# A change to a kernel

A Trainium2 kernel in Tile. Each change is traced through the code before it is run; then its result is given, and at the end why.

## The inputs

From the reference program:

~~~python
D_MODEL = 1024
BATCH = 1
SEQ = 256
DEPTH = 1
CHUNK = 64
N_MEM = 256
N_BRANCH = 4
MIX_W = D_MODEL // 2
CONV_WIDTH = 31
GLA_H = 4
GLA_DK = MIX_W // (2 * GLA_H)
GLA_DV = MIX_W // GLA_H
GLA_LOWRANK = 16
GLA_TAU = 16.0
SB_DH = 64
SB_H = MIX_W // SB_DH
SB_BLOCK = 128
LRU_BLOCKS = 8
LRU_BW = MIX_W // LRU_BLOCKS
LRU_CONV = 4
LRU_C = 8.0
MEM_H = 4
MEM_DH = D_MODEL // MEM_H
N_EXPERTS = 32
TOP_K = 4
MOE_FF = D_MODEL
SWIGLU_LIMIT = 7.0
SWIGLU_ALPHA = 1.702
MOE_BLOCK = 128
LN_EPS = 1e-5
DEEPNORM_ALPHA = (2 * DEPTH) ** 0.25
DEEPNORM_BETA = (8 * DEPTH) ** -0.25
IN_SIZES = (MIX_W, MIX_W,
            GLA_H * GLA_DK, GLA_H * GLA_DK, GLA_H * GLA_DV, GLA_H * GLA_DV, GLA_LOWRANK,
            SB_H * SB_DH, SB_H * SB_DH, SB_H * SB_DH,
            MIX_W, MIX_W,
            N_BRANCH * D_MODEL)
IN_COLS = sum(IN_SIZES)
SPLIT_POINTS = tuple(int(v) for v in np.cumsum(IN_SIZES)[:-1])
kernel_name = "hybrid_streaming_encoder_deepnorm_moe"
~~~

The reference program's inputs, by name, type and shape:

~~~text
x: float32 [1, 256, 1024]
mem: float32 [1, 256, 1024]
ln0_g: float32 [1024]
ln0_b: float32 [1024]
w_in: float32 [1, 1024, 9232]
b_in: float32 [1, 9232]
conv_a_w: float32 [1, 31, 512]
conv_a_b: float32 [1, 512]
ln_a_g: float32 [1, 512]
ln_a_b: float32 [1, 512]
gla_wa2: float32 [1, 16, 256]
gla_ba: float32 [1, 256]
gla_norm_g: float32 [1, 128]
conv_d_w: float32 [1, 4, 512]
conv_d_b: float32 [1, 512]
lru_wa: float32 [1, 8, 64, 64]
lru_ba: float32 [1, 512]
lru_wx: float32 [1, 8, 64, 64]
lru_bx: float32 [1, 512]
lru_lambda: float32 [1, 512]
w_branch: float32 [1, 4, 512, 1024]
w_out: float32 [1, 1024, 1024]
b_out: float32 [1, 1024]
ln1_g: float32 [1, 1024]
ln1_b: float32 [1, 1024]
ca_wq: float32 [1, 1024, 1024]
ca_wk: float32 [1, 1024, 1024]
ca_wv: float32 [1, 1024, 1024]
ca_wo: float32 [1, 1024, 1024]
ln2_g: float32 [1, 1024]
ln2_b: float32 [1, 1024]
router_w: float32 [1, 1024, 32]
router_b: float32 [1, 32]
moe_w1: float32 [1, 32, 1024, 2048]
moe_b1: float32 [1, 32, 2048]
moe_w2: float32 [1, 32, 1024, 1024]
moe_b2: float32 [1, 32, 1024]
ln3_g: float32 [1, 1024]
ln3_b: float32 [1, 1024]
~~~

## The kernel

This version passes the check below. Parts that the changes do not touch are left out, as marked.

~~~python
from contextlib import ExitStack
import concourse.bass as bass
import concourse.tile as tile
from concourse import mybir
from concourse._compat import with_exitstack
F32 = mybir.dt.float32
F32R = mybir.dt.float32r
BF16 = mybir.dt.bfloat16
I32 = mybir.dt.int32
AF = mybir.ActivationFunctionType
ALU = mybir.AluOpType
AX = mybir.AxisListType
ET = mybir.EngineType
PSUM = bass.MemoryType.PSUM
P = 128
D = 1024
T = 256
NT = 2
KD = 8
NE = 32
CAP = 64
NWT = 17
NEARLY = 4
POOL_PART = 4
EPS = 1e-5
ALPHA = 2.0 ** 0.25
GATE_ALPHA = 1.702
LIMIT = 7.0
NEG = -1.0e30
BIG = 1024.0
_COLS = {}
# ... lines 32 to 37 left out
NCOL = _n
@with_exitstack
def hybrid_layer_kernel(ctx: ExitStack, tc: tile.TileContext, t, dbg=None):
    nc = tc.nc
    V, A, G, PE, S = nc.vector, nc.scalar, nc.gpsimd, nc.tensor, nc.sync
    ctx.enter_context(tc.manual_schedule())
    def dump(name, ap):
        if dbg and name in dbg:
            S.dma_start(dbg[name], ap)
    xrow = t["x"].rearrange("b (n p) d -> p (b n) d", p=P)
    cp = ctx.enter_context(tc.tile_pool(name="consts", bufs=1))
    slots = {}
    def open_ring(names, **kw):
        pool = ctx.enter_context(tc.tile_pool(name="ring_" + names[0], bufs=1, reuse_waits="tile", **kw))
        slots.update((n, pool) for n in names)
    def slot(where, shape, name, dt=F32):
        return slots[where].tile(shape, dt, tag=where, name=name)
    open_ring(["m", "raw0", "raw1", "hi0", "hi1", "hi2", "lo0", "lo1", "lo2"])
    pre = ctx.enter_context(ExitStack())
    pmm = pre.enter_context(tc.tile_pool(name="pmm", bufs=2, space=PSUM, reuse_waits="tile"))
    pax = pre.enter_context(tc.tile_pool(name="pax", bufs=2, space=PSUM, reuse_waits="tile"))
    pzs = ExitStack()
    pz = pzs.enter_context(tc.tile_pool(name="pz", bufs=4, space=PSUM, side="right", reuse_waits="tile"))
    br = pre.enter_context(ExitStack())
    bp = br.enter_context(tc.tile_pool(name="branch", bufs=1))
    xs = ctx.enter_context(ExitStack())
    xp = xs.enter_context(tc.tile_pool(name="xp", bufs=1, side="right"))
    xt = [xp.tile([P, D], F32, tag="xt", bufs=2, name=f"xt{i}") for i in range(NT)]
    for i in range(NT):
        S.dma_start(xt[i], xrow[:, i, :])
    cols = cp.tile([P, NCOL], F32, name="cols")
    S.dma_start(cols, t["cols"])
    def col(name, j=0, rows=P):
        o = _COLS[name] + j
        return cols[:rows, o:o + 1]
    def bias_col(c):
        return col("b0", c // P) if c < 2560 else col("b1", (c - 2576) // P)
    ident = cp.tile([P, P], F32, name="ident")
    G.memset(ident, 0.0)
    G.affine_select(out=ident, in_=ident, compare_op=ALU.not_equal, fill=1.0, base=0, pattern=[[-1, P]],
                    channel_multiplier=1)
    eps = cp.tile([P, 1], F32, name="eps")
    G.memset(eps, EPS)
    def aggr(pool, st, tag):
        mv = pool.tile([P, 2], F32, tag=tag + "mv", name=tag + "mv", bufs=2)
        V.bn_aggr(mv, st)
        rstd = pool.tile([P, 1], F32, tag=tag + "rs", name=tag + "rs", bufs=2)
        A.activation(rstd, mv[:, 1:2], AF.Sqrt, bias=eps)
        return mv[:, 0:1], rstd
    def norm(x, mean, rstd):
        V.reciprocal(rstd, rstd)
        V.tensor_scalar(x, x, mean, rstd, ALU.subtract, ALU.mult)
    def split(src, hi, lo):
        A.copy(hi, src)
        V.tensor_tensor(lo, src, hi.bitcast(F32), ALU.subtract)
    def mm3(out, wa, xa, ks, first=True, last=True):
        (wh, wl), (xh, xl) = wa, xa
        for i in ks:
            PE.matmul(out, wh(i), xh(i), start=first and i == ks[0], stop=False)
        for i in ks:
            PE.matmul(out, wh(i), xl(i), start=False, stop=False)
        for i in ks:
            PE.matmul(out, wl(i), xh(i), start=False, stop=last and i == ks[-1])
    class Unit:
        def __init__(self, src, k, c, run):
            self.src, self.k, self.c, self.run = src, k, c, run
            self.i = len(queue)
        def load(self):
            self.raw = slot(f"raw{self.i % 2}", [P, self.k * self.c], "w_f")
            S.dma_start(self.raw, self.src)
        def split(self):
            hi = slot(f"hi{self.i % 3}", [P, self.k * self.c], "w_hi", F32R)
            lo = slot(f"lo{self.i % 3}", [P, self.k * self.c], "w_lo", F32R)
            A.copy(hi, self.raw)
            n = self.k * self.c * POOL_PART // 16
            if n:
                G.tensor_tensor(lo[:, :n], self.raw[:, :n], hi.bitcast(F32)[:, :n], ALU.subtract)
            V.tensor_tensor(lo[:, n:], self.raw[:, n:], hi.bitcast(F32)[:, n:], ALU.subtract)
            self.w = tuple(a.rearrange("p (k c) -> p k c", k=self.k) for a in (hi, lo))
    queue = []
    chains, conv = [], [None]
    def advance():
        for c in sorted(chains, key=lambda c: c is conv[0]):
            try:
                next(c)
            except StopIteration:
                chains.remove(c)
    def finish(c):
        while c in chains:
            advance()
    st_ = {"load": 0, "split": 0, "done": 0}
    def prime(nl, ns):
        while st_["load"] < min(nl, len(queue)):
            queue[st_["load"]].load()
            st_["load"] += 1
        while st_["split"] < min(ns, len(queue)):
            queue[st_["split"]].split()
            st_["split"] += 1
    def step(n=1):
        for _ in range(n):
            i = st_["done"]
            prime(i + 3, i + 2)
            advance()
            prime(i + 4, i + 3)
            r = queue[i].run(queue[i].w)
            next(r)
            advance()
            for _ in r:
                pass
            st_["done"] += 1
    def cm(ps, j, w, x, k, off=0):
        sl = slice(off + j * P, off + (j + 1) * P)
        mm3(ps[:, j, :], (lambda i: w[0][:, i, sl], lambda i: w[1][:, i, sl]),
            (lambda i: x[0][:, i, :], lambda i: x[1][:, i, :]), range(k))
    def tm(ps, n, w, x, k):
        sl = slice(n * P, (n + 1) * P)
        mm3(ps[:, n, :], (lambda i: x[0][:, i, sl], lambda i: x[1][:, i, sl]),
            (lambda i: w[0][:, i, :], lambda i: w[1][:, i, :]), range(k))
    pms, pmi = [(pmm, "mm")], [0]
    def psum():
        pool, tag = pms[pmi[0] % len(pms)]
        pmi[0] += 1
        return pool.tile([P, 2, T], F32, tag=tag, name="ps_mm")
    def to_cm(xn, n, dst, g, b, alloc=None):
        for q in range(2):
            ps = alloc() if alloc else pax.tile([P, 4, P], F32, tag="ax", name="ps_tr")
# ... lines 164 to 166 left out
            for j in range(4):
                k = 4 * q + j
                o = dst[:, k, n * P:(n + 1) * P]
                if q:
                    V.tensor_scalar(o, ps[:, j, :], col(g, k), col(b, k), ALU.mult, ALU.add)
                else:
                    A.activation(o, ps[:, j, :], AF.Identity, bias=col(b, k), scale=col(g, k))
    wi = t["w_in"]
    hT = bp.tile([P, KD, T], F32R, name="hT_lo")
    hTh = bp.tile([P, KD, T], F32R, name="hT_hi")
    hx = (hTh, hT)
    def unit_in(q, f, token_major=False):
        def run(w):
            ps = psum()
            for j in range(2):
                (tm if token_major else cm)(ps, j, w, hx, KD)
                if j == 0:
                    yield
            f(ps)
        queue.append(Unit(wi[q], KD, 256, run))
# ... lines 187 to 189 left out
    held = {}
    def eva_v(q):
        def f(ps):
            held["v", q] = ps
        return f
    def eva_g(q):
        def f(ps):
            sg = ttile(ap, 512, "a_sg").rearrange("p (b t) -> p b t", b=2)
            for j in range(2):
                c = 2 * q + j
                A.activation(sg[:, j, :], ps[:, j, :], AF.Sigmoid, bias=bias_col(512 + c * P))
                V.scalar_tensor_tensor(u[:, c, 30:286], held["v", q][:, j, :], bias_col(c * P), sg[:, j, :], ALU.add, ALU.mult)
        return f
    def ttile(pool, n, tag, bufs=None, dt=F32):
        return pool.tile([P, n], dt, tag=tag, name=tag, bufs=bufs)
    def b4(a):
        return a.rearrange("p (b t) -> p b t", b=4)
    def b2_(a):
        return a.rearrange("p (b t) -> p b t", b=2)
    merged = slot("m", [P, KD, T], "merged")
    hTf = xp.tile([P, KD, T], F32, name="hT_f")
    sts = [xp.tile([P, 2, 6], F32, name=f"st0{n}") for n in range(NT)]
# ... lines 212 to 229 left out
    bb = bp.tile([P, 2, 512], F32, name="bb")
    ones = bp.tile([P, P], F32, name="ones")
    G.memset(ones, 1.0 / 512.0)
    nones = bp.tile([P, P], F32, name="nones")
    G.memset(nones, -1.0)
    ntri = bp.tile([P, P], F32, name="ntri")
    G.affine_select(out=ntri, in_=nones, compare_op=ALU.is_ge, fill=0.0, base=0, pattern=[[-1, P]],
                    channel_multiplier=1)
    identb = bp.tile([P, P], BF16, name="identb")
    G.tensor_copy(identb, ident)
    zmask = bp.tile([P, 3, P], BF16, name="zmask")
# ... lines 241 to 244 left out
    cmaskf = bp.tile([P, P], F32, name="cmaskf")
# ... lines 246 to 249 left out
    cmask = bp.tile([P, P], I32, name="cmask")
    G.tensor_copy(cmask, cmaskf)
    rst = bp.tile([P, 512], F32, name="rst")
    G.memset(rst, 1.0)
    G.memset(rst.rearrange("p (c s) -> p c s", s=64)[:, :, 0:1], 0.0)
    wlr = bp.tile([P, KD * 16], F32, name="wlr")
    wlr_lo = bp.tile([P, KD * 16], F32R, name="wlr_lo")
    wlr_hi = bp.tile([P, KD * 16], F32R, name="wlr_hi")
    wa2 = bp.tile([16, 256], F32, name="wa2")
    lru = bp.tile([P, 2, 4, 64], F32, name="lru")
    def small_loads():
        S.dma_start(wlr, t["w_lr"])
        S.dma_start(wa2, t["gla_wa2"])
        S.dma_start(bb[:, 0, :], t["b_in"][0:1, 1536:2048].to_broadcast([P, 512]))
        S.dma_start(bb[:, 1, :], t["b_in"][0:1, 3600:4112].to_broadcast([P, 512]))
        for m in range(2):
            for par in range(2):
                S.dma_start(lru[par * 64:(par + 1) * 64, m], t[("lru_wa", "lru_wx")[m]].rearrange("(j q) c d -> q c j d", q=2)[par])
    ap = br.enter_context(tc.tile_pool(name="br_a", bufs=1))
# ... lines 269 to 271 left out
    def ysplit(n, src):
        yh[n] = ap.tile([P, 4, T], F32R, tag="yhi", bufs=2, name=f"yh{n}")
        yl[n] = ap.tile([P, 4, T], F32R, tag="ylo", bufs=2, name=f"yl{n}")
        split(src, yh[n], yl[n])
    taps_per_step = 2
    def chain_conv():
        n = 0
        for c in range(4):
            for j in range(31):
                if j == 0:
                    V.tensor_scalar(ca[:, c, :], u[:, c, 0:T], col("caw", c), col("cab", c), ALU.mult, ALU.add)
                else:
                    V.scalar_tensor_tensor(ca[:, c, :], u[:, c, j:j + T], col("caw", 4 * j + c), ca[:, c, :],
                                           ALU.mult, ALU.add)
                n += 1
                if n % taps_per_step == 0:
                    yield
    def chain_a():
        sq = b4(ttile(ap, 4 * T, "u", dt=F32))
        ps_m = pax.tile([P, T], F32, tag="ax", name="ps_am")
        for c in range(4):
            PE.matmul(ps_m, ones, ca[:, c, :], start=c == 0, stop=c == 3)
        V.tensor_tensor(ca, ca, ps_m[:, None, :].to_broadcast([P, 4, T]), ALU.subtract)
        A.activation(sq, ca, AF.Square)
        yield
        yield
        ps_m = pax.tile([P, T], F32, tag="ax", name="ps_av")
        for c in range(4):
            PE.matmul(ps_m, ones, sq[:, c, :], start=c == 0, stop=c == 3)
        rs = ttile(ap, T, "a_rs")
        V.tensor_scalar(rs, ps_m, EPS, None, ALU.add)
        A.activation(rs, rs, AF.Sqrt)
        V.reciprocal(rs, rs)
        V.tensor_tensor(ca, ca, rs[:, None, :].to_broadcast([P, 4, T]), ALU.mult)
        yield
        yield
# ... lines 308 to 310 left out
        V.tensor_tensor(ca, ca, sq, ALU.mult)
        dump("y_a", ca)
        yield
        yield
        ysplit(0, ca)
    xc_ = br.enter_context(ExitStack())
    tcp = xc_.enter_context(tc.tile_pool(name="br_c", bufs=1, reuse_waits="tile"))
    qc, kc = b4(ttile(tcp, 4 * T, "qc")), b4(ttile(tcp, 4 * T, "kc"))
    vc = ttile(tcp, 1024, "vc").rearrange("p (n c) -> p n c", n=NT)
    def ec_q(q):
        def f(ps):
            for j in range(2):
                V.tensor_scalar(qc[:, 2 * q + j, :], ps[:, j, :], bias_col(2576 + q * 256 + j * P), 0.125, ALU.add, ALU.mult)
        return f
    def ec_k(q):
        def f(ps):
            for j in range(2):
                A.activation(kc[:, 2 * q + j, :], ps[:, j, :], AF.Identity, bias=bias_col(3088 + q * 256 + j * P))
        return f
    def ec_v(q):
        def f(ps):
            V.tensor_tensor(vc[:, :, q * 256:(q + 1) * 256], ps,
                            bb[:, 1:2, q * 256:(q + 1) * 256].to_broadcast([P, 2, 256]), ALU.add)
        return f
    zm = zmask.rearrange("p a b -> p (a b)")
    def chain_c():
        yh[2] = ap.tile([P, 4, T], F32R, tag="yhi", bufs=2, name="yh2")
        yl[2] = ap.tile([P, 4, T], F32R, tag="ylo", bufs=2, name="yl2")
        prev = None
        for hp in range(5):
            args, sps = [], []
            if hp < 4:
                for par in range(2):
                    rows = slice(par * 64, par * 64 + 64)
                    arg = pz.tile([P, 384], F32, tag="z", name="ps_z")
                    PE.matmul(arg[:, 0:256], kc[rows, hp, 0:P], qc[rows, hp, :], start=True, stop=False, skip_group_check=True)
                    PE.matmul(arg[:, 256:384], kc[rows, hp, P:T], qc[rows, hp, P:T], start=False, stop=False, skip_group_check=True)
                    args.append(arg)
                for arg in args:
                    PE.matmul(arg, identb, zm, start=False, stop=False, skip_group_check=True)
                    ab = ttile(tcp, 384, "c_ab", 3)
                    V.tensor_scalar(ab, arg, 40.0, None, ALU.min)
                    sps.append(ab)
            yield
            ws = []
            if prev is not None:
                for arg in prev:
                    w = ttile(tcp, 384, "c_w", 2)
# ... lines 359 to 368 left out
            for arg, ab in zip(args, sps):
                PE.matmul(arg, ntri, ab, start=False, stop=False, skip_group_check=True)
                PE.matmul(arg[:, P:T], nones, ab[:, 256:384], start=False, stop=True, skip_group_check=True)
            if prev is not None:
                ps = pax.tile([P, T], F32, tag="ax", name="ps_yc")
                for par in range(2):
                    h = 2 * (hp - 1) + par
                    o = ps[par * 64:par * 64 + 64, :]
                    PE.matmul(o, vc[:, 0, h * 64:(h + 1) * 64], ws[par][:, 0:256], start=True, stop=False, skip_group_check=True)
                    PE.matmul(o[:, P:T], vc[:, 1, h * 64:(h + 1) * 64], ws[par][:, 256:384], start=False, stop=True, skip_group_check=True)
                split(ps, yh[2][:, hp - 1, :], yl[2][:, hp - 1, :])
            prev = args
            yield
    xs = ctx.enter_context(ExitStack())
    tb = xs.enter_context(tc.tile_pool(name="br_b", bufs=1, side="right", reuse_waits="tile"))
# ... lines 384 to 387 left out
    def chain_b0():
# ... lines 389 to 393 left out
        ps_l = pax.tile([16, T], F32, tag="ax", name="ps_lr")
        mm3(ps_l, (lambda i: lrh[:, i, :], lambda i: lrl[:, i, :]), (lambda i: hTh[:, i, :], lambda i: hT[:, i, :]), range(KD))
        lr = tb.tile([16, T], F32, tag="lr", name="lr")
        V.tensor_scalar(lr, ps_l, col("blr", 0, 16), None, ALU.add)
        yield
        yield
        ps_x = pax.tile([P, 2, T], F32, tag="ax", name="ps_ga")
# ... lines 401 to 417 left out
    def eb_q(ps):
        for j in range(2):
            V.scalar_tensor_tensor(qd[:, j, :], ps[:, j, :], bias_col(1024 + j * P), e1[:, j * T:(j + 1) * T], ALU.add, ALU.mult)
        chains.append(chain_b())
    def eb_k(ps):
        for j in range(2):
            V.scalar_tensor_tensor(ki[:, j, :], ps[:, j, :], bias_col(1280 + j * P), e2[:, j * T:(j + 1) * T], ALU.add, ALU.mult)
            V.scalar_tensor_tensor(ke[:, j, :], ps[:, j, :], bias_col(1280 + j * P), e3[:, j * T:(j + 1) * T], ALU.add, ALU.mult)
    def eb_v(q):
        def f(ps):
            V.tensor_tensor(vb[:, :, q * 256:(q + 1) * 256], ps,
                            bb[:, 0:1, q * 256:(q + 1) * 256].to_broadcast([P, 2, 256]), ALU.add)
        return f
    def eb_r(q):
        def f(ps):
            for j in range(2):
                c = 2 * q + j
                A.activation(sil[:, c, :], ps[:, j, :], AF.Sigmoid, bias=bias_col(2048 + c * P))
                V.scalar_tensor_tensor(sil[:, c, :], ps[:, j, :], bias_col(2048 + c * P), sil[:, c, :], ALU.add, ALU.mult)
        return f
    sil_ready = []
    def chain_b():
        st = ttile(tb, 8 * P, "st").rearrange("p (n h t) -> p n h t", n=NT, h=4)
        G.memset(st, 0.0)
        for par in range(2):
            ps = pax.tile([P, 4, P], F32, tag="ax", name="ps_st")
# ... lines 444 to 454 left out
        ps = pax.tile([P, 4, P], F32, tag="ax", name="ps_ke")
# ... lines 456 to 463 left out
        for c in range(3):
            ps = pax.tile([P, 2, P], F32, tag="ax", name="ps_kv")
            n, rows = c // 2, slice((c % 2) * 64, (c % 2) * 64 + 64)
            for h in range(4):
                PE.matmul(ps[(h % 2) * 64:(h % 2) * 64 + 64, h // 2, :], ket[rows, n, h // 2, (h % 2) * 64:(h % 2) * 64 + 64],
                          vb[rows, n, h * P:(h + 1) * P], start=True, stop=True, skip_group_check=True)
            if c == 0:
                V.tensor_copy(stt[:, 0], ps)
            else:
                for j in range(2):
                    V.scalar_tensor_tensor(stt[:, c, j, :], stt[:, c - 1, j, :], e1c[:, j, c, 63:64], ps[:, j, :], ALU.mult, ALU.add)
# ... lines 475 to 477 left out
        for n in range(NT):
            for par in range(2):
                hr = slice(par * 64, par * 64 + 64)
                ps = pax.tile([P, 2, P], F32, tag="ax", name="ps_o")
                for j in range(2):
                    h = 2 * j + par
                    PE.matmul(ps[:, j, :], st[:, n, h, :], vb[:, n, h * P:(h + 1) * P], start=True, stop=False,
                              skip_group_check=True)
                    for cc in range(2):
                        c = 2 * n + cc
                        if c:
                            PE.matmul(ps[cc * 64:cc * 64 + 64, j, :], qd[hr, j, c * 64:(c + 1) * 64],
                                      stt[hr, c - 1, j, :], start=False, stop=True, skip_group_check=True)
                A.copy(ob[:, n].rearrange("p (j q) v -> p q j v", q=2)[:, par], ps)
            if n == 0:
# ... lines 493 to 504 left out
        V.reciprocal(ms, ms)
        G.tensor_tensor(obf, obf, ms[:, :, None].to_broadcast([P, 8, P]), ALU.mult)
        yield
        yield
# ... lines 509 to 512 left out
        for n in range(NT):
            ps = pax.tile([P, 4, P], F32, tag="ax", name="ps_oT")
            for h in range(4):
                PE.transpose(ps[:, h, :], ob[:, n, h, :], ident)
            V.scalar_tensor_tensor(yb[:, :, n * P:(n + 1) * P], ps, col("gng"), sil[:, :, n * P:(n + 1) * P], ALU.mult, ALU.mult)
        dump("y_b", yb)
        yield
        yield
        ysplit(1, yb)
    td = xs.enter_context(tc.tile_pool(name="br_d", bufs=1, side="right", reuse_waits="tile"))
    xd = td.tile([P, 4, 260], F32, name="xd")
# ... lines 524 to 526 left out
    def ed_x(q):
        def f(ps):
            for j in range(2):
                A.activation(xd[:, 2 * q + j, 3:259], ps[:, j, :], AF.Identity, bias=bias_col(4112 + q * 256 + j * P))
        return f
    def ed_g(q):
        def f(ps):
            for j in range(2):
                A.activation(gl[:, 2 * q + j, :], ps[:, j, :], AF.Gelu_apprx_tanh, bias=bias_col(4624 + q * 256 + j * P))
            if q == 1:
                gl_ready.append(1)
        return f
    gl_ready = []
    def chain_d():
# ... lines 541 to 550 left out
        A.activation(l_e, l_e, AF.Exp, scale=-1.0)
        V.tensor_scalar(l_s, l_e, 2.0, None, ALU.add)
        V.reciprocal(l_s, l_s)
        V.tensor_tensor(l_s, l_s, l_e, ALU.mult)
        V.tensor_tensor(l_q, l_s, l_s, ALU.mult)
        V.memset(c8, 1.0 / 17.0)
        for m in (15, 13, 11, 9, 7, 5, 3, 1):
            V.tensor_tensor(c8, c8, l_q, ALU.mult)
            V.tensor_scalar(c8, c8, 1.0 / m, None, ALU.add)
        V.tensor_tensor(c8, c8, l_s, ALU.mult)
        V.tensor_scalar(l_e, lam, 0.0, 8.0, ALU.min, ALU.mult)
# ... lines 562 to 567 left out
        t2 = xd2.enter_context(tc.tile_pool(name="br_d2", bufs=1, reuse_waits="tile"))
        dr, di, th = (b4(ttile(t2, 4 * T, n)) for n in ("d_r", "d_i", "d_th"))
        ri = (dr, di)
        for m in range(2):
            for q in range(2):
                ps = pax.tile([P, 2, T], F32, tag="ax", name="ps_ri")
                for j in range(2):
                    c = 2 * q + j
                    for par in range(2):
                        rows = slice(par * 64, (par + 1) * 64)
                        PE.matmul(ps[rows, j, :], lru[rows, m, c, :], xc[rows, c, :], start=True, stop=True,
                                  skip_group_check=True)
                for j in range(2):
                    c = 2 * q + j
# ... lines 582 to 606 left out
        V.tensor_tensor(th, th, gl, ALU.mult)
        dump("y_d", th)
        yield
        yield
        ysplit(3, th)
    def unit_gate(n, q):
        def run(w):
            ps = psum()
            cm(ps, 0, w, hx, KD)
            yield
            cm(ps, 1, w, hx, KD)
            g = ap.tile([P, 2, T], F32, tag="gate", name="gate", bufs=4)
            gates[n, q] = g
            for j in range(2):
                A.activation(g[:, j, :], ps[:, j, :], AF.Sigmoid, bias=bias_col(5136 + n * D + q * 256 + j * P))
        queue.append(Unit(wi[20 + 4 * n + q], KD, 256, run))
    def unit_wb(n, hf, first):
        def run(w):
            for qq in range(2):
# ... lines 626 to 633 left out
                if first:
                    V.tensor_tensor(m, ps, g, ALU.mult)
                else:
                    V.tensor_tensor(g, ps, g, ALU.mult)
                    G.tensor_tensor(m, m, g, ALU.add)
# ... lines 639 to 654 left out
    for i, n in enumerate((2, 1, 3, 0)):
        if n == 0:
# ... lines 657 to 659 left out
            unit_wb(n, 1, False)
        else:
            for hf in range(2):
                unit_gate(n, 2 * hf)
                unit_gate(n, 2 * hf + 1)
                unit_wb(n, hf, i == 0)
    NMIX = len(queue)
    def until(n):
        step(n - st_["done"])
# ... lines 669 to 685 left out
    pm4 = pm4s.enter_context(tc.tile_pool(name="pm4", bufs=4, space=PSUM, side="right", reuse_waits="tile"))
# ... lines 687 to 695 left out
    p3 = small.enter_context(tc.tile_pool(name="p3", bufs=1, side="right", reuse_waits="tile"))
    def bcast(name):
        o = p3.tile([P, D], F32, tag="bcast", name="bc_" + name, bufs=4)
        S.dma_start(o, t[name].rearrange("(o d) -> o d", o=1).to_broadcast([P, D]))
        return o
    mf = slot("f", [P, KD, T], "memT_f")
    mTh, mTl = (slot(x, [P, KD, T], "memT_" + x, F32R) for x in ("x0", "x1"))
    mx = (mTh, mTl)
    h = slot("h", [P, NT, D], "h")
    st1 = [p3.tile([P, 4, 6], F32, tag="st", bufs=4, name=f"st1{n}") for n in range(NT)]
    def chain_mem():
# ... lines 707 to 709 left out
        for q in range(4):
# ... lines 711 to 714 left out
            if q < 2:
                V.tensor_scalar(h[:, q, :], h[:, q, :], *mr0[q], ALU.subtract, ALU.mult)
                G.tensor_tensor(h[:, q, :], h[:, q, :], g0, ALU.mult)
            else:
                G.tensor_tensor(h[:, q - 2, :], h[:, q - 2, :], b0, ALU.add)
        yield
# ... lines 721 to 723 left out
    def unit_k(q):
        def run(w):
            ps = psum()
            cm(ps, 0, w, mx, KD)
            yield
            cm(ps, 1, w, mx, KD)
            A.copy(kT[:, 2 * q:2 * q + 2, :], ps)
        queue.append(Unit(t["ca_wk"][q], KD, 256, run))
    def unit_out(q):
        def run(w):
            sl = slice(q * 256, (q + 1) * 256)
            ps = psum()
            tm(ps, 0, w, merged_x, KD)
            yield
            tm(ps, 1, w, merged_x, KD)
            for n in range(NT):
                V.tensor_tensor(h[:, n, sl], h[:, n, sl], ps[:, n, :], ALU.add)
                V.bn_stats(st1[n][:, q, :], h[:, n, sl])
        queue.append(Unit(t["w_out"][q], KD, 256, run))
    def unit_q(q):
        def run(w):
            ps = psum()
            cm(ps, 0, w, h1x, KD)
            yield
            cm(ps, 1, w, h1x, KD)
            A.activation(qT[:, 2 * q:2 * q + 2, :], ps, AF.Copy, scale=0.0625)
            chains.append(chain_att(q))
        queue.append(Unit(t["ca_wq"][q], KD, 256, run))
    def unit_v(q):
        def run(w):
            ps = psum()
            tm(ps, 0, w, mx, KD)
            yield
            tm(ps, 1, w, mx, KD)
            V.tensor_copy(vm[:, :, q * 256:(q + 1) * 256], ps)
            v_done.append(q)
        queue.append(Unit(t["ca_wv"][q], KD, 256, run))
    def half(ps, n, w, ks, first, last):
        sl = slice(n * P, (n + 1) * P)
        mm3(ps, (lambda i: oT[0][:, i, sl], lambda i: oT[1][:, i, sl]),
            (lambda i: w[0][:, i, :], lambda i: w[1][:, i, :]), ks, first, last)
    def eva_o(q, n, ps):
        sl = slice(q * 256, (q + 1) * 256)
        V.scalar_tensor_tensor(h[:, n, sl], h[:, n, sl], ALPHA, ps, ALU.mult, ALU.add)
        V.bn_stats(st2[n][:, q, :], h[:, n, sl])
    def unit_o(q):
        def run(w):
# ... lines 771 to 784 left out
            elif q == 2:
                w2 = (w, queue[st_["done"] + 1].w)
                pss = (ps, [psum()[:, 0, :] for _ in range(NT)])
                for n in range(NT):
                    for i in range(2):
                        half(pss[i][n], n, w2[i], range(8), True, True)
                        eva_o(2 + i, n, pss[i][n])
                        if n == 1 and i == 0:
                            ln2_in(0)
                            ln2_split(0)
                            ln2_out(0)
                    if n == 0:
                        ln2_norm(0)
                        yield
            else:
                yield
        queue.append(Unit(t["ca_wo"][q], KD, 256, run))
# ... lines 802 to 815 left out
    assert not chains, chains
    dump("merged", merged)
    br.close()
    open_ring(["k", "v", "ah", "al", "e1", "e2", "b"])
    rt = ctx.enter_context(tc.tile_pool(name="routing", bufs=1, reuse_waits="tile"))
    merged_x = (slot("ah", [P, KD, T], "merged_hi", F32R), slot("al", [P, KD, T], "merged_lo", F32R))
    for q in range(4):
        sl = slice(2 * q, 2 * q + 2)
        split(merged[:, sl, :], merged_x[0][:, sl, :], merged_x[1][:, sl, :])
    kT = slot("k", [P, KD, T], "kT")
    vm = slot("v", [P, NT, D], "vm")
    ring = ["e1", "e2", "f", "k", "m", "raw0", "raw1", "hi1", "lo1", "hi2", "lo2", "hi0", "lo0", "ah", "al", "v"]
    ring_order = ring + (ring[:8] + ["h", "b"] + ring[8:]) * (12 * NE // len(ring))
    stream = []
    for e in range(NE + 1):
        if e < NE:
            stream += [(0, e, k) for k in range(KD)]
        if e:
            stream += [(1, e - 1, k) for k in range(KD // 2)]
    w1, w2 = [[] for _ in range(NE)], [[] for _ in range(NE)]
    loaded = [0]
    def load_experts(n):
        while loaded[0] < min(n, len(stream)):
# ... lines 839 to 841 left out
            if which == 0:
                w = slot(where, [P, 2 * D], "w1")
                S.dma_start(w, t["moe_w1"][e, k * P:(k + 1) * P, :])
                w1[e].append(w)
            else:
                w = slot(where, [P, 2, D], "w2")
                S.dma_start(w, t["moe_w2"][e, k * 256:(k + 1) * 256, :].rearrange("(j p) c -> p j c", p=P))
                w2[e].append(w)
    misc = slot("b", [P, 2 * D], "misc")
    b2 = misc[:NE, 0:D]
    rw = misc[:, D:D + KD * NE].rearrange("p (k e) -> p k e", k=KD)
    rb = misc[:, D + KD * NE:D + (KD + 1) * NE]
    b1f = slot("e1", [96, 2 * D], "b1f")
    tri = rt.tile([P, P], BF16, name="tri")
    onesb = rt.tile([P, P], BF16, name="onesb")
    ones32 = rt.tile([P, NE], F32, name="ones32")
    iota = rt.tile([P, T], F32, name="iota")
    aident = rt.tile([P, P], F32, name="aident")
    b1s = rt.tile([96, 2 * D], BF16, name="b1s")
    sel = rt.tile([96, NE], BF16, name="sel")
    def chain_const():
# ... lines 863 to 866 left out
        G.affine_select(out=tri, in_=tri, compare_op=ALU.is_gt, fill=0.0, base=0, pattern=[[1, P]], channel_multiplier=-1)
        G.memset(onesb, 1.0)
        G.memset(ones32, 1.0)
        G.iota(iota, pattern=[[1, T]], base=-int(BIG), channel_multiplier=0, allow_small_or_imprecise_dtypes=True)
# ... lines 871 to 889 left out
    step(5)
    h1x = (slot("ah", [P, KD, T], "h1T_hi", F32R), slot("al", [P, KD, T], "h1T_lo", F32R))
    hf = slot("f", [P, KD, T], "h1T_f")
    g1, b1 = bcast("ln1_g"), bcast("ln1_b")
    def chain_ln1():
# ... lines 895 to 904 left out
        for n in range(NT):
            G.tensor_tensor(h[:, n, :], h[:, n, :], g1, ALU.mult)
            G.tensor_tensor(h[:, n, :], h[:, n, :], b1, ALU.add)
            dump(f"h1_{n}", h[:, n, :])
    chains.append(chain_ln1())
    step(3)
    qT = slot("m", [P, KD, T], "qT")
    v_done = []
    oT = []
    def chain_att(hd):
        yield
        pr = p3.tile([P, NT, T], F32, tag="pr", name="pr", bufs=4)
        ps = pax.tile([P, NT, T], F32, tag="ax", name="ps_sc")
# ... lines 918 to 920 left out
        mx_ = p3.tile([P, NT], F32, tag="mx", name="mx", bufs=2)
        sm = p3.tile([P, NT], F32, tag="sm", name="sm", bufs=2)
        V.tensor_reduce(mx_, ps, AX.X, ALU.max, negate=True)
        for n in range(NT):
            A.activation(pr[:, n, :], ps[:, n, :], AF.Exp, bias=mx_[:, n:n + 1], accum_out=sm[:, n:n + 1])
        V.reciprocal(sm, sm)
        V.tensor_tensor(pr, pr, sm[:, :, None].to_broadcast([P, NT, T]), ALU.mult)
        while hd not in v_done:
            yield
        pt = p3.tile([P, 2, T], F32, tag="pt", name="pt", bufs=2)
        ps = pax.tile([P, 2, T], F32, tag="ax", name="ps_pt")
# ... lines 932 to 936 left out
        if not oT:
            oT.extend([slot("ah", [P, KD, T], "oT_hi", F32R), slot("al", [P, KD, T], "oT_lo", F32R)])
        ps = pax.tile([P, 2, T], F32, tag="ax", name="ps_ov")
        for j in range(2):
# ... lines 941 to 949 left out
    st2 = [p3.tile([P, 4, 6], F32, tag="st", bufs=4, name=f"st2{n}") for n in range(NT)]
    xhi = slot("x0", [P, NT, D], "xhi", F32R)
    xlo = slot("x1", [P, NT, D], "xlo", F32R)
    scr = p3.tile([P, 1], F32, name="scr")
    h2T = [None]
    def ln2_norm(n):
        norm(h[:, n, :], *aggr(p3, st2[n], "l2"))
    def ln2_in(n):
        to_cm(h[:, n, :], n, h2T[0], "ln2g", "ln2b", lambda: psum()[:, :, :].rearrange("p a (b c) -> p (a b) c", c=P))
    def ln2_split(n):
        A.copy(xhi[:, n, :], h[:, n, :])
        (G if n else V).tensor_tensor(xlo[:, n, :], h[:, n, :], xhi[:, n, :].bitcast(F32), ALU.subtract)
    def ln2_out(n):
        G.tensor_tensor(h[:, n, :], h[:, n, :], g2, ALU.mult)
        G.tensor_tensor(h[:, n, :], h[:, n, :], b2g, ALU.add)
        dump(f"h2_{n}", h[:, n, :])
    step(2)
    assert not chains, chains
    h2T[0] = slot("v", [P, KD, T], "h2T")
    A.activation(scr, eps, AF.Sqrt)
    load_experts(len(ring) - 1)
    step(2)
    ln2_norm(1)
    gate = rt.tile([P, NT, NE], F32, name="gate")
    key = rt.tile([P, NT, NE], F32, name="key")
    mskb = rt.tile([P, NT, NE], BF16, name="mskb")
    cnt = rt.tile([1, NE], I32, name="cnt")
    def r(nm, w=NE):
        return p3.tile([P, w], F32, tag="r_" + nm, name="r_" + nm, bufs=2)
    def logits(n):
        ps = pax.tile([P, NE], F32, tag="ax", name="ps_lg")
        for k in range(KD):
            PE.matmul(ps, h2T[0][:, k, n * P:(n + 1) * P], rw[:, k, :], start=k == 0, stop=k == KD - 1)
        return ps
    def choose(n, ps):
        lg, m8, eq, ceq, nd, ex, sm, m, ng = (r("lg"), r("m8", 8), r("eq"), r("ceq"), r("nd", 4), r("ex"),
                                              r("sum", 1), r("mask"), r("ng", 1))
        V.tensor_tensor(lg, ps, rb, ALU.add)
        dump(f"lg_{n}", lg)
        V.max(m8, lg)
        thr = m8[:, 3:4]
        V.tensor_scalar(eq, lg, thr, None, ALU.is_equal)
        V.tensor_scalar(nd, m8[:, 0:4], thr, None, ALU.is_equal)
        V.tensor_reduce(sm, nd, AX.X, ALU.add)
        yield
        V.tensor_tensor_scan(ceq, ones32, eq, 0.0, ALU.mult, ALU.add)
        V.tensor_scalar(ng, m8[:, 0:1], -1.0, None, ALU.mult)
        V.scalar_tensor_tensor(eq, ceq, sm, eq, ALU.is_le, ALU.mult)
        A.activation(ex, lg, AF.Exp, bias=ng)
        V.scalar_tensor_tensor(m, lg, thr, eq, ALU.is_gt, ALU.add)
        V.tensor_copy(mskb[:, n, :], m)
        yield m, ex
    def place(n, m):
        ps = pax.tile([P, NE], F32, tag="ax", name="ps_pos")
        if n:
            PE.matmul(ps, onesb, mskb[:, 0, :], start=True, stop=False)
        PE.matmul(ps, tri, mskb[:, n, :], start=n == 0, stop=True)
        V.scalar_tensor_tensor(key[:, n, :], m, -BIG, ps, ALU.mult, ALU.add)
    def gates_of(n, m, ex):
        s2 = r("s2", 1)
        V.scalar_tensor_tensor(ex, ex, 1.0, m, ALU.mult, ALU.mult, accum_out=s2)
        V.reciprocal(s2, s2)
        V.tensor_scalar(gate[:, n, :], ex, s2, None, ALU.mult)
    A.activation(scr, eps, AF.Exp)
    c0 = choose(0, logits(0))
    next(c0)
    ln2_in(1)
    m0, ex0 = next(c0)
    pm4s.close()
    pacc = ctx.enter_context(tc.tile_pool(name="pacc", bufs=1, space=PSUM, side="right", reuse_waits="tile"))
    acc = [[pacc.tile([P, 512], F32, name=f"acc{n}{q}") for q in range(2)] for n in range(NT)]
    def residual(n, q):
        PE.matmul(acc[n][q], aident, h[:, n, q * 512:(q + 1) * 512], start=True, stop=False, skip_group_check=True)
    def onehot(sg, e0, blk):
        ne = sg.shape[2]
        for n in range(NT):
            V.tensor_tensor(sg[:, n], iota[:, None, blk * CAP:(blk + 1) * CAP].to_broadcast([P, ne, CAP]),
                            key[:, n, e0:e0 + ne, None].to_broadcast([P, ne, CAP]), ALU.is_equal)
            yield
        yield
    sg0 = rt.tile([P, NT, 4, CAP], F32R, tag="sg4", name="sg4")
    one0 = onehot(sg0, 0, 0)
    lg1 = logits(1)
    place(0, m0)
    ln2_split(1)
    ln2_out(1)
    residual(0, 0)
    c1 = choose(1, lg1)
    next(c1)
    next(one0)
    m1, ex1 = next(c1)
    place(1, m1)
    next(one0)
    gates_of(0, m0, ex0)
    gates_of(1, m1, ex1)
    A.activation(scr, eps, AF.Sigmoid)
    gT = rt.tile([NE, T], F32, name="gT")
    def bias2(n):
        for q in range(2):
            PE.matmul(acc[n][q], gT[:, n * P:(n + 1) * P], b2[:, q * 512:(q + 1) * 512], start=False, stop=False,
                      skip_group_check=True)
    def route_rest():
        ps = one_bank([P, NE], "ps_cnt")
        for n in range(NT):
            PE.matmul(ps, onesb, mskb[:, n, :], start=n == 0, stop=n == NT - 1)
        V.tensor_copy(cnt, ps[0:1, :])
        dump("cnt", cnt)
        dump("gate", gate)
        ps = one_bank([NE, T], "ps_gT")
        for n in range(NT):
            PE.transpose(ps[:, n * P:(n + 1) * P], gate[:, n, :], ident)
        V.tensor_copy(gT, ps)
    small.close()
    pre.close()
    mp = ctx.enter_context(tc.tile_pool(name="moe", bufs=1, side="right", reuse_waits="tile"))
    xg = mp.tile([P, KD, 4, CAP], F32, name="xg")
    xo = mp.tile([P, KD, 1, CAP], F32, name="xo")
    ph = ctx.enter_context(tc.tile_pool(name="ph", bufs=1, space=PSUM, reuse_waits="tile"))
    py = ctx.enter_context(tc.tile_pool(name="py", bufs=2, space=PSUM, reuse_waits="tile"))
    def gather(e0, blk, xg, sg=None):
        ne = xg.shape[2]
        if sg is None:
            sg = (rt if ne > 1 else mp).tile([P, NT, ne, CAP], F32R, tag=f"sg{ne}", name=f"sg{ne}")
            for _ in onehot(sg, e0, blk):
                pass
        if ne == 1:
            pss = [py.tile([P, KD, CAP], F32, tag="y", name="ps_g")]
        else:
            pss = [ph.tile([P, 4, ne * CAP], F32, tag="h", name="ps_g4")]
            pss += [py.tile([P, 2, ne * CAP], F32, tag="y", name="ps_g") for _ in range(2)]
        ps_k = [ps[:, j, :] for ps in pss for j in range(ps.shape[1])]
        for k, ps in enumerate(ps_k):
            i = 0
            for n in range(NT):
                for xx in (xhi, xlo):
                    PE.matmul(ps, xx[:, n, k * P:(k + 1) * P], sg[:, n].rearrange("p e s -> p (e s)"),
                              start=i == 0, stop=i == 3)
                    i += 1
        for k, ps in enumerate(ps_k):
            o = xg[:, k].rearrange("p e s -> p (e s)")
            if k % 4 < 2:
                A.activation(o, ps, AF.Identity, bias=col("ln2b", k), scale=col("ln2g", k))
            else:
                V.tensor_scalar(o, ps, col("ln2g", k), col("ln2b", k), ALU.mult, ALU.add)
    def one_bank(shape, name):
        return py.tile(shape, F32, tag="y", name=name)
    def up(e, xg):
        hp_ = ph.tile([P, 2, 512], F32, tag="h", name="ps_h")
        for m in range(2):
            for i in range(2):
                c = (2 * m + i) * 512
                PE.matmul(hp_[i * 64:i * 64 + 64, m, :], sel[:, e:e + 1].to_broadcast([96, CAP]), b1s[:, c:c + 512],
                          start=True, stop=False, skip_group_check=True)
        for k in range(KD):
            for m in range(2):
                for i in range(2):
                    c = (2 * m + i) * 512
                    PE.matmul(hp_[i * 64:i * 64 + 64, m, :], xg[:, k, e % xg.shape[2], :], w1[e][k][:, c:c + 512],
                              start=False, stop=k == KD - 1, skip_group_check=True)
        return hp_
    def swiglu(hp_, g):
        sg = mp.tile([P, 512], F32, tag="sg", name="sg")
        V.tensor_scalar(g, hp_[:, 0, :], LIMIT, None, ALU.min)
        A.activation(sg, g, AF.Sigmoid, scale=GATE_ALPHA)
        V.tensor_scalar(hp_[:, 1, :], hp_[:, 1, :], LIMIT, -LIMIT, ALU.min, ALU.max)
        V.scalar_tensor_tensor(g, hp_[:, 1, :], 1.0, g, ALU.add, ALU.mult)
        V.tensor_tensor(g, g, sg, ALU.mult)
    def transpose_act(act, tag):
        ps = py.tile([P, 4, 2, CAP], F32, tag="y", name="ps_at")
        for j in range(4):
            PE.transpose(ps[:, j].rearrange("p i s -> p (i s)"), act[:, j * P:(j + 1) * P], ident)
        at = mp.tile([P, 4, 2, CAP], F32, tag=tag, name=tag)
        V.tensor_copy(at, ps)
        return at
    def scatter(e, blk, tag):
        sg = mp.tile([P, NT, 2, CAP], F32, tag="sc", name="sc")
        for n in range(NT):
            V.tensor_scalar(sg[:, n], iota[:, None, blk * CAP:(blk + 1) * CAP].to_broadcast([P, 2, CAP]),
                            key[:, n, e:e + 1], gate[:, n, e:e + 1], ALU.is_equal, ALU.mult)
        ps = py.tile([P, NT, P], F32, tag="y", name="ps_sc")
        for n in range(NT):
            PE.transpose(ps[:, n, :], sg[:, n].rearrange("p a s -> p (a s)"), ident)
        o = mp.tile([P, NT, P], F32, tag=tag, name=tag)
        A.copy(o, ps)
        return o
    def down(e, at):
        ps = py.tile([P, 512], F32, tag="y", name="ps_y")
        for i in range(2):
            for j in range(4):
                k = 4 * i + j
                for q in range(2):
                    PE.matmul(ps[q * 64:q * 64 + 64, :], at[:, j, i, :], w2[e][k // 2][:, k % 2, q * 512:(q + 1) * 512],
                              start=k == 0, stop=k == KD - 1, skip_group_check=True)
        y = mp.tile([P, 512], F32, tag="y", name="y")
        A.copy(y, ps)
        return y
    def combine(y, sc, last=False):
        for n in range(NT):
            for q in range(2):
                rows = slice(q * 64, q * 64 + 64)
                PE.matmul(acc[n][q], sc[rows, n, :], y[rows, :], start=False, stop=last, skip_group_check=True)
    engines = [ET.PE, ET.Activation, ET.DVE]
    NB = T // CAP
    act0 = mp.tile([P, 512], F32, name="act0")
    acts = [[mp.tile([P, 512], F32, name=f"act{b}{i}") for b in range(1, NB)] for i in range(2)]
    def overflow_up(e, b, n_e):
        with tc.If(n_e > b * CAP, preferred_fallthrough_block=False):
            if b + 1 < NB:
                overflow_up(e, b + 1, n_e)
            gather(e, b, xo)
            swiglu(up(e, xo), acts[e % 2][b - 1])
    def overflow_down(e, b, n_e):
        with tc.If(n_e > b * CAP, preferred_fallthrough_block=False):
            if b + 1 < NB:
                overflow_down(e, b + 1, n_e)
            at = transpose_act(acts[e % 2][b - 1], "ao")
            so = scatter(e, b, "to")
            combine(down(e, at), so)
    gather(0, 0, xg, sg0)
    route_rest()
    n_e = [None] * NE
    at = None
    eps3 = mp.tile([P, 1], F32, name="eps3")
    for e in range(NE + 1):
        load_experts(12 * (e + 2) + 12)
        if e < NE:
            n_e[e] = nc.values_load(cnt[0:1, e:e + 1], engines=engines, min_val=0, max_val=T)
            overflow_up(e, 1, n_e[e])
            hp_ = up(e, xg)
        if e:
            sc = scatter(e - 1, 0, "ta")
            overflow_down(e - 1, 1, n_e[e - 1])
        if e < NE:
            swiglu(hp_, act0)
        if e:
            y = down(e - 1, at)
            if e == NE:
                A.activation(eps3, eps, AF.Sqrt)
        else:
            residual(0, 1)
            residual(1, 0)
            residual(1, 1)
            bias2(0)
            bias2(1)
        if e < NE:
            if e % 4 == 3 and e + 1 < NE:
                gather(e + 1, 0, xg)
            at = transpose_act(act0, "at")
        if e:
            combine(y, sc, e == NE)
    g3 = slot("e1", [P, D], "g3")
    b3_ = slot("e2", [P, D], "b3")
    S.dma_start(g3, t["ln3_g"].rearrange("(o d) -> o d", o=1).to_broadcast([P, D]))
    S.dma_start(b3_, t["ln3_b"].rearrange("(o d) -> o d", o=1).to_broadcast([P, D]))
    orow = t["out"].rearrange("b (n p) d -> p (b n) d", p=P)
    r = slot("f", [P, NT, D], "r")
    st = [mp.tile([P, 2, 6], F32, name=f"l3st{n}") for n in range(NT)]
    mr = []
    def sl(q):
        return slice(q * 512, (q + 1) * 512)
    def stats(n, q):
        V.bn_stats(st[n][:, q, :], acc[n][q])
        if q:
            mr.append(aggr(mp, st[n], "l3"))
    def centre(n, q):
        V.scalar_tensor_tensor(r[:, n, sl(q)], acc[n][q], mr[n][0], g3[:, sl(q)], ALU.subtract, ALU.mult)
    def scale(n, q):
        o = r[:, n, sl(q)]
        if q == 0:
            V.scalar_tensor_tensor(o, o, mr[n][1], b3_[:, sl(q)], ALU.mult, ALU.add)
        else:
            A.mul(o, o, mr[n][1])
            G.tensor_tensor(o, o, b3_[:, sl(q)], ALU.add)
        S.dma_start(orow[:, n, sl(q)], o)
    stats(0, 0)
    stats(0, 1)
    centre(0, 1)
    V.reciprocal(mr[0][1], mr[0][1])
    scale(0, 1)
    stats(1, 0)
    stats(1, 1)
    centre(1, 1)
    V.reciprocal(mr[1][1], mr[1][1])
    scale(1, 1)
    centre(0, 0)
    scale(0, 0)
    centre(1, 0)
    scale(1, 0)
def _tiles(np, w, cols):
    k, n = w.shape
    a = w.reshape(k // P, P, n // cols, cols).transpose(2, 1, 0, 3)
    return np.ascontiguousarray(a).reshape(n // cols, P, k // P * cols)
def _layout(inputs):
    import numpy as np
    i = {k: np.asarray(v) for k, v in inputs.items()}
    f = np.float32
    def colmat(v):
        return np.ascontiguousarray(v.reshape(-1, P).T)
    w_in, b_in = i["w_in"][0], i["b_in"][0]
    blr = np.zeros((P, 1), f)
    blr[:16, 0] = b_in[2560:2576]
    cols = np.concatenate(
        [colmat(b_in[:2560]), colmat(b_in[2576:]), blr, colmat(i["ln0_g"]), colmat(i["ln0_b"]), colmat(i["conv_a_w"]),
         colmat(i["conv_a_b"]), colmat(i["ln_a_g"]), colmat(i["ln_a_b"]), colmat(i["gla_ba"]), colmat(i["gla_norm_g"]),
         colmat(i["conv_d_w"]), colmat(i["conv_d_b"]), colmat(i["lru_ba"]), colmat(i["lru_bx"]),
         colmat(i["lru_lambda"]), colmat(i["ln1_g"]), colmat(i["ln1_b"]), colmat(i["ln2_g"]), colmat(i["ln2_b"])], axis=1)
    out = {
        "x": i["x"], "cols": cols, "b_in": i["b_in"],
        "w_in": np.concatenate([_tiles(np, w_in[:, :2560], 256), _tiles(np, w_in[:, 2576:], 256)]),
        "w_lr": _tiles(np, w_in[:, 2560:2576], 16)[0],
        "gla_wa2": i["gla_wa2"][0], "lru_wa": i["lru_wa"][0], "lru_wx": i["lru_wx"][0],
        "w_branch": np.concatenate([_tiles(np, i["w_branch"][0, n], 512) for n in range(4)]),
        "w_out": _tiles(np, i["w_out"][0], 256), "ca_wq": _tiles(np, i["ca_wq"][0], 256),
        "ca_wk": _tiles(np, i["ca_wk"][0], 256), "ca_wv": _tiles(np, i["ca_wv"][0], 256),
        "ca_wo": _tiles(np, i["ca_wo"][0], 256),
        "memT": i["mem"][0].T.reshape(KD, P, T).transpose(1, 0, 2),
        "router_w": i["router_w"][0].reshape(KD, P, NE).transpose(1, 0, 2), "router_b": i["router_b"][0],
        "ln0_g": i["ln0_g"], "ln0_b": i["ln0_b"], "b_out": i["b_out"][0],
        "moe_w1": i["moe_w1"][0], "moe_b1": i["moe_b1"][0], "moe_w2": i["moe_w2"][0], "moe_b2": i["moe_b2"][0],
        **{f"ln{l}_{c}": i[f"ln{l}_{c}"][0] for l in (1, 2, 3) for c in "gb"},
    }
    return {k: np.ascontiguousarray(v) for k, v in out.items()}
_OUTS = [("out", (1, T, D), "float32")]
def kernel(**inputs):
    import numpy as np
    import concourse.bacc as bacc
    from concourse.bass_utils import run_bass_kernel_spmd
    nc = bacc.Bacc("TRN2", target_bir_lowering=False, num_devices=1)
    arrays, aps = {}, {}
    for name, a in _layout(inputs).items():
        arrays[f"in_{name}"] = a
        aps[name] = nc.dram_tensor(f"in_{name}", a.shape, mybir.dt.from_np(a.dtype), kind="ExternalInput").ap()
    for name, shape, dtype in _OUTS:
        aps[name] = nc.dram_tensor(name, shape, mybir.dt.from_np(np.dtype(dtype)), kind="ExternalOutput").ap()
    with tile.TileContext(nc) as tc:
        hybrid_layer_kernel(tc, aps)
    r = run_bass_kernel_spmd(nc, [arrays], core_ids=[0])
    return r.results[0]["out"]
~~~

## The check

Each version is built for the chip and then run in the instruction-level simulator with its race detector on. The run must end, and the outputs must be finite and agree with the reference within bounds. A version can fail by a data race, a semaphore race, a deadlock, NaN or inf, wrong values, a read of memory that it has not written, or a refusal by the build. The simulator fills memory that was never written with NaN and refuses most reads of bytes that still belong to an earlier tile. Tile gives a tile its slot at its first write; tiles of one tag take their slots in the order in which the code first writes them, while other ready work may be reordered; a deadlock over slots is found when the kernel is built. The race detector takes semaphore waits and drains, with what follows from them, as order. Queue order serves between TensorE's matmuls and transposes, except in the row-tile case below; on another engine it does not order a compute instruction's write after an earlier compute instruction's read, whatever the distance. It also counts as data races, when nothing orders them, two engines on one PSUM bank and 32-partition quadrant, reads included; two matmuls from different row tiles of one tiling mode into one bank and quadrant; and two Pool instructions in which different Q7 cores both read or both write the same 16 partitions, the cores being counted from each operand's start partition. A wait on an engine's compute instruction covers its earlier compute instructions. Most reads of SBUF or PSUM bytes last written under another tensor's name are refused, padding included.

## Change 1, to the kernel above

~~~diff
--- before.py
+++ after.py
@@ -1039,7 +1039,12 @@
     next(one0)
     m1, ex1 = next(c1)
     place(1, m1)
+    ps = pax.tile([P, NE], F32, tag="ax", name="ps_cnt")
+    for n in range(NT):
+        PE.matmul(ps, onesb, mskb[:, n, :], start=n == 0, stop=n == NT - 1)
     next(one0)
+    V.tensor_copy(cnt, ps[0:1, :])
+    dump("cnt", cnt)
     gates_of(0, m0, ex0)
     gates_of(1, m1, ex1)
     A.activation(scr, eps, AF.Sigmoid)
@@ -1048,12 +1053,7 @@
         for q in range(2):
             PE.matmul(acc[n][q], gT[:, n * P:(n + 1) * P], b2[:, q * 512:(q + 1) * 512], start=False, stop=False,
                       skip_group_check=True)
-    def route_rest():
-        ps = one_bank([P, NE], "ps_cnt")
-        for n in range(NT):
-            PE.matmul(ps, onesb, mskb[:, n, :], start=n == 0, stop=n == NT - 1)
-        V.tensor_copy(cnt, ps[0:1, :])
-        dump("cnt", cnt)
+    def gates_t():
         dump("gate", gate)
         ps = one_bank([NE, T], "ps_gT")
         for n in range(NT):
@@ -1121,7 +1121,7 @@
         at = mp.tile([P, 4, 2, CAP], F32, tag=tag, name=tag)
         V.tensor_copy(at, ps)
         return at
-    def scatter(e, blk, tag):
+    def scatter(e, blk, tag, o=None):
         sg = mp.tile([P, NT, 2, CAP], F32, tag="sc", name="sc")
         for n in range(NT):
             V.tensor_scalar(sg[:, n], iota[:, None, blk * CAP:(blk + 1) * CAP].to_broadcast([P, 2, CAP]),
@@ -1129,17 +1129,17 @@
         ps = py.tile([P, NT, P], F32, tag="y", name="ps_sc")
         for n in range(NT):
             PE.transpose(ps[:, n, :], sg[:, n].rearrange("p a s -> p (a s)"), ident)
-        o = mp.tile([P, NT, P], F32, tag=tag, name=tag)
+        o = o or mp.tile([P, NT, P], F32, tag=tag, name=tag)
         A.copy(o, ps)
         return o
-    def down(e, at):
+    def down(e, at, before_last=None):
         ps = py.tile([P, 512], F32, tag="y", name="ps_y")
-        for i in range(2):
-            for j in range(4):
-                k = 4 * i + j
-                for q in range(2):
-                    PE.matmul(ps[q * 64:q * 64 + 64, :], at[:, j, i, :], w2[e][k // 2][:, k % 2, q * 512:(q + 1) * 512],
-                              start=k == 0, stop=k == KD - 1, skip_group_check=True)
+        for k in range(KD):
+            if before_last and k == KD - 2:
+                before_last()
+            for q in range(2):
+                PE.matmul(ps[q * 64:q * 64 + 64, :], at[:, k % 4, k // 4, :], w2[e][k // 2][:, k % 2, q * 512:(q + 1) * 512],
+                          start=k == 0, stop=k == KD - 1, skip_group_check=True)
         y = mp.tile([P, 512], F32, tag="y", name="y")
         A.copy(y, ps)
         return y
@@ -1166,7 +1166,6 @@
             so = scatter(e, b, "to")
             combine(down(e, at), so)
     gather(0, 0, xg, sg0)
-    route_rest()
     n_e = [None] * NE
     at = None
     eps3 = mp.tile([P, 1], F32, name="eps3")
@@ -1177,15 +1176,16 @@
             overflow_up(e, 1, n_e[e])
             hp_ = up(e, xg)
         if e:
-            sc = scatter(e - 1, 0, "ta")
+            sc = scatter(e - 1, 0, "ta", slot("h", [P, NT, P], "tl") if e == NE else None)
             overflow_down(e - 1, 1, n_e[e - 1])
         if e < NE:
             swiglu(hp_, act0)
         if e:
-            y = down(e - 1, at)
+            y = down(e - 1, at, (lambda: combine(*pend)) if e == NE else None)
             if e == NE:
                 A.activation(eps3, eps, AF.Sqrt)
         else:
+            gates_t()
             residual(0, 1)
             residual(1, 0)
             residual(1, 1)
@@ -1195,7 +1195,8 @@
             if e % 4 == 3 and e + 1 < NE:
                 gather(e + 1, 0, xg)
             at = transpose_act(act0, "at")
-        if e:
+        pend = (y, sc) if e else None
+        if e and e != NE - 1:
             combine(y, sc, e == NE)
     g3 = slot("e1", [P, D], "g3")
     b3_ = slot("e2", [P, D], "b3")
~~~

### Trace

1. The hunks in order.
- After `place(1, m1)`: a `ps_cnt` tile from `pax`, tag "ax", two matmuls into it, then after `next(one0)` a copy to `cnt`.
- `route_rest` becomes `gates_t`, which keeps only the `gate` dump, the `ps_gT` transposes and the write of `gT`.
- `scatter` takes an optional `o`.
- `down` takes `before_last` and runs one loop over `k`; `ps_y` and `y` keep tag "y" of `py` and of `mp`.
- The `route_rest()` call goes.
- At e = 32, `scatter` gets `slot("h", [P, NT, P], "tl")`, and `down` gets a lambda running `combine(*pend)`.
- `gates_t()` runs in the `else` branch at e = 0.
- `pend = (y, sc)` is set on each trip from e = 1, and the combine at e = 31 is skipped.

2. Count matmuls. They read `onesb` and `mskb[:, n, :]`. `mskb` row 0 is written by `V.tensor_copy(mskb[:, n, :], m)` before `m0, ex0 = next(c0)` returns, row 1 before `m1, ex1 = next(c1)` returns. Both stand above the new lines.
The "ax" tag has two buffers. The order there is `ps_lg` of logits(1), `ps_pos` of place(0), `ps_pos` of place(1), `ps_cnt`. Is an older one still held by a later reader? `ps_lg` is read by `V.tensor_tensor(lg, ps, rb, ALU.add)` in `next(c1)`, and place(0)'s tile by its own `scalar_tensor_tensor`; both come earlier. `ps_cnt` reuses one of the two slots, which is therefore releasable.

3. Copy to `cnt`. `V.tensor_copy(cnt, ps[0:1, :])` reads PSUM as fp32 and writes an int32 SBUF tile of `rt`. That is legal for VectorE and is the old instruction from a tile of another pool. `pre.close()` comes after it. `nc.values_load(cnt[0:1, e:e + 1], ...)` first occurs in the loop, after the write. The name `ps` at function level hides nothing, since each helper that uses `ps` assigns or receives its own.

4. `gates_t` at e = 0. Does anything read `gT` before it? Its only reader is `bias2`, called after `gates_t()` in the same branch. `gate` is read by `scatter`, first at e = 1, and is written by `gates_of` before the loop. `overflow_up(0, ...)` calls `gather`, which reads `iota` and `key` and not `gT`. The `py` tile from `one_bank` is used up by `V.tensor_copy(gT, ps)` before `transpose_act` takes another. `residual(0, 0)` precedes `bias2(0)`, and the other three residuals also come first, so each accumulator bank starts with its `start=True` matmul.

5. `down`, reordered. Old k = 4*i + j with `at[:, j, i, :]`; new `at[:, k % 4, k // 4, :]`. For k = 0 this is [0, 0], for k = 5 it is j = 1, i = 1, for k = 7 it is j = 3, i = 1. The sequence is unchanged. With `before_last`, at k = 6 the matmuls of `combine(*pend)` enter between those of the open group in `ps_y`. They target `acc`, other banks than the `py` slot, so no bits of `ps_y` are cleared.

6. The `h` slot at e = 32. The line picking `where` in `load_experts` is left out, so which weight sits there last cannot be shown directly. If it walks `ring_order` by `loaded[0]`, the 384 loads put entry 8 of the 18-entry cycle last at index 16 + 18*19 + 8 = 366. The stream there is the w2 part of trip 30, indices 364 to 367, so expert 29, finished by trip 30. Nothing printed makes this slot block. The tile needs 2*128*4 = 1024 bytes, below the 8 KiB of that slot's others. At that trip "ta" still holds the scatter result of expert 30, and the new one lives in "tl", so those two do not clash.

7. Deferred combine, ordinary trips. At e = 1, `y = down(0, at)` writes `y` in `mp`, tag "y", and `combine(y, sc, False)` reads it. The pool is `tc.tile_pool(name="moe", bufs=1, ...)`, and `y = mp.tile([P, 512], F32, tag="y", name="y")` gives no other count, so this tag has one slot. At e = 2, `overflow_down(1, 1, ...)` calls `down`, whose `A.copy(y, ps)` takes that slot after the combine of e = 1. At e = 16 it is the same: the combine of expert 14 ended trip 15. The slot is free each time.

8. The last two trips. At e = 31, `y = down(30, at)` puts Y30 in the only "y" slot. `if e and e != NE - 1` is false, so no combine reads it yet; `pend` is (Y30, sc30).
At e = 32 the code emits, in order:
- `sc = scatter(31, 0, "ta", ...)`, which does not touch tag "y" of `mp`;
- `overflow_down(31, 1, n_e[31])`;
- `y = down(31, at, lambda)`, in which `combine(*pend)` reads Y30.

Does the main `down(31)` clash? It runs `combine(*pend)` at k = 6 and `A.copy(y, ps)` after k = 7, so its own `y` is first written after the last read of Y30. That order is sound by itself.

9. The middle item of step 8. `overflow_down` recurses while `b + 1 < NB`, with NB = 4, so the innermost body, b = 3, comes first. Each body holds `combine(down(e, at), so)`, and that `down` also allocates `mp` tag "y" and writes it with `A.copy(y, ps)`. The build traces these bodies whatever count the run would give, since `n_e` is a runtime value.
The first write in the b = 3 body needs Y30's slot. Y30 is released only after all its accessors, including the four-matmul `combine(*pend)` emitted later, outside the `If`.

10. Could that combine be moved ahead of the conditional block, making the slot free? `combine(*pend)` writes `acc[n][q]` by `PE.matmul(acc[n][q], sc[rows, n, :], y[rows, :], start=False, ...)`. The overflow bodies end in `combine(down(e, at), so)`, which writes the same `acc[n][q]` earlier in the code. The deferred one is therefore behind the overflow one by the write-after-write dependence, and also by TensorE queue order. The `If` contents form one unit, so no part of it may be interleaved with the later matmuls. The chain closes: the overflow `A.copy(y, ps)` waits for the release of Y30; the release waits for `combine(*pend)`; that waits for the overflow combine, which reads the tile `A.copy` writes.

11. Remaining places. The final `combine(y, sc, e == NE)` at e = 32 has `last=True`, after the deferred one with `last=False`, and nothing else follows into `acc`, so the sum itself would be complete. `o or mp.tile(...)` tests a tile object for truth; no printed line shows how a tile answers that, so nothing is built on it.

12. Weighing. The count, `gates_t` and loop reorder hold up on the printed lines, and the two scatter results have separate storage. The single "y" slot does not: Y30 is kept alive across `overflow_down(31, ...)`, whose three `down` calls need the same slot. The cycle is independent of data and of scheduling freedom, and slot deadlocks are found at build, before any simulated value. The forecast is a deadlock reported while the kernel is built.

Verdict before the run: it deadlocks (chance of passing: 4 in 100).

### Result

The version deadlocked.

~~~text
DeadlockException: Deadlock detected!
Tile y_21196 (needed by I-21161, BassTileConditionalBlock from kernel.py::1162) is waiting for a slot of tag 'y' (without tag= or offset=, a tile's tag is its name) of pool 'moe' (bufs=1); all of that tag's slots are held by y_21144.
If the tiles on a line above must be live at the same time, raise bufs= for their tag or give some of them another tag.
  line 1285, in kernel: with tile.TileContext(nc) as tc:
~~~

## Trying a fix

Steps 8 to 10 found it: `y_21144` is Y30, holding the only slot of tag 'y' in 'moe' (bufs=1); `y_21196` is a `y` inside `overflow_down(31, ...)`, whose `tc.If` is line 1162. Y30 needs storage of its own until `combine(*pend)`.

~~~diff
--- before.py
+++ after.py
@@ -1133,5 +1133,5 @@
         A.copy(o, ps)
         return o
-    def down(e, at, before_last=None):
+    def down(e, at, before_last=None, y=None):
         ps = py.tile([P, 512], F32, tag="y", name="ps_y")
         for k in range(KD):
@@ -1141,5 +1141,6 @@
                 PE.matmul(ps[q * 64:q * 64 + 64, :], at[:, k % 4, k // 4, :], w2[e][k // 2][:, k % 2, q * 512:(q + 1) * 512],
                           start=k == 0, stop=k == KD - 1, skip_group_check=True)
-        y = mp.tile([P, 512], F32, tag="y", name="y")
+        if y is None:
+            y = mp.tile([P, 512], F32, tag="y", name="y")
         A.copy(y, ps)
         return y
@@ -1182,5 +1183,6 @@
             swiglu(hp_, act0)
         if e:
-            y = down(e - 1, at, (lambda: combine(*pend)) if e == NE else None)
+            y = down(e - 1, at, (lambda: combine(*pend)) if e == NE else None,
+                     slot("b", [P, 512], "yl") if e == NE - 1 else None)
             if e == NE:
                 A.activation(eps3, eps, AF.Sqrt)
~~~

Y30 moves to ring slot "b", so tag 'y' is free for the three overflow bodies and for Y31. If `load_experts` walks `ring_order`, "b" last holds load 25 + 18*19 = 367, a w2 tile of expert 29, finished in trip 30. The 2048 bytes fit its 8 KiB, and `moe` does not grow. The weak points are that left-out walk and a fault that the deadlock may have hidden. Chance of passing: 88 in 100.

The patched version passed the check.

The run confirms that the build finishes and the outputs pass; it was not run on a chip. The patch cures the fault for the check and gives up no part of the change, only the ring slot "b" from trip 31 on. The forecast's load 367 rests on the left-out walk, as its "If" says.

## Why change 1 failed

A tile's slot is freed only after all its accessors, and a conditional block is one unit for the scheduler. A tile kept across such a block may therefore not hold the only slot that the block needs when its last reader is ordered behind the block. The message shows the wait itself, a conditional block that needs a slot which `y_21144` holds; that the last reader comes behind the block is read from the code, through the shared `acc`. Before the change, `combine` read `y` in its own trip, ahead of the next block.

On a chip. The build stops while the instructions are being ordered, so no program exists and nothing reaches a chip.

The trace in hindsight. The forecast of the trace was right, by the real cause, and steps 8 to 10 decided it. Recounted: 8 + 31 × 12 + 4 = 384 loads; trip 30's w2 loads are 364 to 367, for expert 29. If the walk follows `ring_order`, "h" comes last at 24 + 18 × 19 = 366 and "b" at 367.

Step 6 rested on the left-out `where` line and said so. Step 11's doubt about `o or mp.tile(...)` is settled in part: the patched version passes with it, though which operand it chose is not shown. That pass also shows that the early count, `gates_t`, the loop over `k` and the deferred combine are accepted together by this check.

To carry over. When the last reader of a tile is moved to a later loop trip, list every allocation of that tag between the old and the new place, conditional bodies included, and compare with `bufs`. Then check whether the moved reader is itself ordered behind those bodies, here through `acc`.
